# A change to a kernel

A Trainium2 kernel in Tile. Each change is traced through the code before it is run; then its result is given, and at the end why.

## The inputs

From the reference program:

~~~python
D_MODEL = 1024
BATCH = 1
SEQ = 512
DEPTH = 1
DILATED_GROUPS = ((128, 1), (512, 4), (2048, 16))
N_ATT_GROUPS = 3
ATT_HEADS_PER_GROUP = 4
ATT_HEAD_DIM = 128
ATT_WIDTH = N_ATT_GROUPS * ATT_HEADS_PER_GROUP * ATT_HEAD_DIM
ATT_OUT_WIDTH = ATT_HEADS_PER_GROUP * ATT_HEAD_DIM
ATT_Q_BLOCK = 128
ROPE_THETA = 500000.0
ROPE_DIMS = ATT_HEAD_DIM // 4
MLSTM_HEADS = 4
MLSTM_WIDTH = D_MODEL
MLSTM_HEAD_DIM = MLSTM_WIDTH // MLSTM_HEADS
MLSTM_CHUNK = 64
CONV_WIDTH = 4
D_FF = ((8 * D_MODEL // 3 + 127) // 128) * 128
RMS_EPS = 1e-6
COL_SIZES = (ATT_WIDTH, ATT_WIDTH, ATT_WIDTH, 2 * MLSTM_WIDTH, MLSTM_WIDTH, MLSTM_WIDTH,
             MLSTM_HEADS, MLSTM_HEADS, D_MODEL, D_MODEL)
IN_WIDTH = 3 * ATT_WIDTH + 4 * MLSTM_WIDTH + 2 * MLSTM_HEADS + 2 * D_MODEL
DEPTH_2 = 2
N_MIXERS = 2
N_HEADS = 16
HEAD_DIM = 64
N_KV_HEADS = 4
GROUP = N_HEADS // N_KV_HEADS
IDX_HEADS = 8
IDX_DIM = 64
TOPK_MAX = 256
Q_BLOCK = 128
ROPE_THETA_2 = 10000.0
CONV_WIDTH_2 = 3
def setup_inputs(seed=0):
    out = dict(first_inputs(seed))
    for name, value in second_inputs(seed + 1).items():
        if name != "x":
            out[name + "_2"] = value
    return out
def setup_inputs(seed=0):
    import zlib
    import numpy as np
    out = dict(_drawn_inputs(seed))
    spreads = {}
    factors = {'conv_b': 8.0,
     'mlstm_i_bias': 64.0,
     'ffn2_post_g': 3.201,
     'norm1_g_2': 6.359,
     'norm2_g_2': 8.0,
     'attn_q_norm_g_2': 8.0,
     'attn_k_norm_g_2': 8.0,
     'idx_k_ln_g_2': 8.0,
     'idx_k_ln_b_2': 8.0}
    for name, (base, spread) in spreads.items():
        noise = np.random.default_rng([zlib.crc32(name.encode()), seed]).standard_normal(out[name].shape)
        drawn = base * np.exp(spread * noise) if base else spread * noise
        out[name] = __import__('jax').numpy.asarray(drawn.astype(out[name].dtype))
    for name, factor in factors.items():
        out[name] = (out[name] * factor).astype(out[name].dtype)
    return out
~~~

## The kernel

This version passes the check below. Parts that the changes do not touch are left out, as marked.

~~~python
import math
from contextlib import ExitStack
import numpy as np
import concourse.bass as bass
import concourse.tile as tile
from concourse import mybir
from concourse._compat import with_exitstack
F32 = mybir.dt.float32
F32R = mybir.dt.float32r
BF = mybir.dt.bfloat16
I32 = mybir.dt.int32
AF = mybir.ActivationFunctionType
ALU = mybir.AluOpType
AX = mybir.AxisListType
P = 128
S = 512
D = 1024
ND = D // P
NT = S // P
DFF = 2816
EPS = 1e-6
NEG = -1e30
STAGES = ("ffn1", "mix", "ffn2", "dsa", "ffn3", "conv", "ffn4")
MIX_COLS = {}
# ... lines 25 to 29 left out
DSA_COLS = {"q": 0, "k": 1024, "v": 1280, "qi": 1536, "ki": 2048, "wi": 2112}
C_ID, C_INV, C_PERM, C_ZSEL, C_EXP, C_MASK, C_ROPC, C_ROPS, C_END = (
    0, 128, 130, 258, 458, 714, 1866, 2378, 2890)
C_KEEP = C_PERM
# ... lines 34 to 60 left out
class Weights:
    NRAW, NHL = 3, 4
    def __init__(self, nc, raw_pool, hl_pool, aside_pools, plan):
        self.nc, self.rp, self.hp, self.ap = nc, raw_pool, hl_pool, aside_pools
        self.units = []
        self.chunks = []
        for key, src, kt, cols, subs, aside in plan:
            self.chunks.append((src, kt, cols, len(self.units) + len(subs)))
            for s in subs:
                self.units.append((key, len(self.chunks) - 1, s, aside))
        self.raw = {}
        self.parts = {}
        self.n_load = self.n_split = self.n_take = self.n_done = self.n_ring = 0
        self.pool_lo = False
    def _load(self):
        src, kt, cols, _ = self.chunks[self.n_load]
        t = self.rp.tile([P, kt, cols], F32, tag="raw", name=f"raw{self.n_load}")
        self.nc.sync.dma_start(t, src)
        self.raw[self.n_load] = t
        self.n_load += 1
    def _loads(self):
        whole = 0
        if self.n_split < len(self.units):
            whole = self.units[self.n_split][1]
        else:
            whole = len(self.chunks)
        while self.n_load < min(len(self.chunks), whole + self.NRAW):
            self._load()
    def pump(self, most=None):
        nc = self.nc
        todo = len(self.units) if most is None else most
        while self.n_split < min(len(self.units), self.n_done + 2 * self.NHL) and todo:
# ... lines 93 to 100 left out
            hi, lo = (p.tile(shape, F32R, tag=t, name=f"{t}{self.n_split}") for p, t in pools)
# ... lines 102 to 108 left out
    def take(self, key):
        if self.n_split <= self.n_take:
            self.pump()
        assert self.units[self.n_take][0] == key, (self.units[self.n_take][0], key)
        got = self.parts.pop(self.n_take)
        self.n_take += 1
        return got
    def done(self):
        self.n_ring -= not self.units[self.n_done][3]
        self.n_done += 1
        self.pump()
def chunk_T(key, w, k0, kt, c0, cols, aside=False):
    src = w[k0 * P:(k0 + kt) * P, c0:c0 + cols].rearrange("(k p) c -> p k c", p=P)
    subs = [(0, kt, c, min(c + P, cols)) for c in range(0, cols, P)]
    return (key, src, kt, cols, subs, aside)
def chunk_N(key, w, k0, kt, c0, cols):
    src = w[k0 * P:(k0 + kt) * P, c0:c0 + cols].rearrange("(k p) c -> p k c", p=P)
    subs = [(k, k + 2, 0, cols) for k in range(0, kt, 2)]
    return (key, src, kt, cols, subs, False)
HALVES = ((0, 12), (12, 10))
def plan_out(key, w):
    plan = [chunk_T(key, w, 0, ND, c, 256) for c in range(0, D - 256, 256)]
    plan.append(chunk_T(key, w, 0, ND, D - 256, P))
    return plan + [chunk_T(key, w, k, ND // 2, D - P, P, True) for k in (0, ND // 2)]
def plan_ffn(n, wg, wu, wd, aside=True):
    plan = []
    for t0, nt in HALVES:
# ... lines 136 to 146 left out
def plan_mix(A):
    w = A["w_in"][0]
    C = MIX_COLS
# ... lines 150 to 156 left out
    def qk(n):
        return [chunk_T("mix", w, 0, ND, C["qk"] + o + 256 * n, 256) for o in (0, 1024)]
# ... lines 159 to 171 left out
def plan_dsa(A):
    w = A["attn_w_in_2"][0]
    C = DSA_COLS
    plan = [chunk_T("dsa", w, 0, ND, C["ki"], 72)]
    plan += [chunk_T("dsa", w, 0, ND, C["qi"] + 256 * c, 256) for c in range(2)]
    plan.append(chunk_T("dsa", w, 0, ND, C["k"], 256))
    plan += [chunk_T("dsa", w, 0, ND, C["q"] + 256 * c, 256) for c in range(4)]
    plan.append(chunk_T("dsa", w, 0, ND, C["v"], 256))
    return plan + plan_out("dsa", A["attn_w_out_2"][0])
def plan_conv(A):
    w = A["conv_w_in_2"][0]
    plan = []
    for d in range(0, ND, 2):
        for n in (1, 2, 0):
            plan.append(chunk_T("conv", w, 0, ND, D * n + P * d, 256))
    return plan + plan_out("conv", A["conv_w_out_2"][0])
@with_exitstack
def body(ctx: ExitStack, tc: tile.TileContext, A: dict, consts: bass.AP, out: bass.AP,
# ... lines 190 to 193 left out
    cp = ctx.enter_context(tc.tile_pool(name="cst", bufs=1))
    bp = ctx.enter_context(tc.tile_pool(name="big", bufs=1))
    rawp = ctx.enter_context(tc.tile_pool(name="raw", bufs=Weights.NRAW))
    hlp = ctx.enter_context(tc.tile_pool(name="hl", bufs=Weights.NHL))
    tp = ctx.enter_context(tc.tile_pool(name="tmp", bufs=4))
    sp = ctx.enter_context(tc.tile_pool(name="side", bufs=2))
    sp1 = ctx.enter_context(tc.tile_pool(name="side1", bufs=2))
    cl = ctx.enter_context(tc.tile_pool(name="col", bufs=8))
    pmm = ctx.enter_context(tc.tile_pool(name="pmm", bufs=4, space=bass.MemoryType.PSUM))
    pbg = ctx.enter_context(tc.tile_pool(name="pbg", bufs=1, space=bass.MemoryType.PSUM))
    uniq = [0]
    def nm(s):
        uniq[0] += 1
        return f"{s}_{uniq[0]}"
    def big(tag, dt=F32, shape=(P, S)):
        return bp.tile(list(shape), dt, tag=tag, name=nm(tag))
    def tmp(shape=(P, S), dt=F32):
        return tp.tile(list(shape), dt, tag="t", name=nm("t"))
    def side(tag, shape, dt=F32):
        return sp.tile(list(shape), dt, tag=tag, name=nm(tag))
    def colt(shape=(P, 4)):
        return cl.tile(list(shape), F32, tag="col", name=nm("col"))
    def pm():
        return pmm.tile([P, S], F32, tag="mm", name=nm("mm"))
    def pb(tag):
        return pbg.tile([P, 1024], F32, tag=tag, name=nm(tag))
# ... lines 220 to 225 left out
        elif st in ("ffn3", "ffn4"):
# ... lines 227 to 234 left out
    W = Weights(nc, rawp, hlp, (((sp, "ada_w"), (sp, "ada_w")), ((sp1, "wide"), (sp1, "wide"))), plan)
    xn = {}
    for j in range(NT):
        for h in range(2):
            xn[j, h] = big(f"U{2 * j + h}")
            nc.sync.dma_start(xn[j, h], A["x"][0, P * j:P * (j + 1), S * h:S * (h + 1)])
    cst = cp.tile([P, C_KEEP], F32, tag="cst", name="cst")
    nc.scalar.dma_start(cst, consts[:, 0:C_KEEP])
    ident = cst[:, C_ID:C_ID + P]
    masks = cp.tile([P, 1152], BF, tag="masks", name="masks")
    nc.gpsimd.dma_start(masks, consts[:, C_MASK:C_MASK + 1152])
    dram = ctx.enter_context(tc.tile_pool(name="dram", bufs=1, space=bass.MemoryType.DRAM))
    inv_col, sgn_col = cst[:, C_INV:C_INV + 1], cst[:, C_INV + 1:C_INV + 2]
    W.pump()
    ones = cp.tile([P, P], F32, tag="ones", name="ones")
    nc.vector.memset(ones, 1.0)
    mhalf = cp.tile([P, 4], F32, tag="mhalf", name="mhalf")
    nc.vector.memset(mhalf, -0.5)
# ... lines 253 to 255 left out
    for n in ("ffn1_pre_g", "ffn1_post_g", "mix_pre_g", "mix_post_g", "ffn2_pre_g", "ffn2_post_g",
              "mlstm_head_g", "conv_b", "norm1_g_2", "norm2_g_2", "conv_w_2"):
        a = A[n]
        if n == "conv_w_2":
            a = a[0]
        r = a.shape[0] * a.shape[1] // P
        nc.scalar.dma_start(rowsA[at:at + r, :], a.rearrange("l (r p) -> (l r) p", p=P))
        colA[n] = at
# ... lines 264 to 268 left out
    nc.scalar.dma_start(rowsB[64:72, :], A["c_2"].rearrange("l (r p) -> (l r) p", p=P))
    for i, n in enumerate(("attn_q_norm_g_2", "attn_k_norm_g_2", "idx_k_ln_g_2", "idx_k_ln_b_2")):
        for h in range(2):
            nc.scalar.dma_start(rowsB[72 + i:73 + i, 64 * h:64 * h + 64], A[n])
    gb = cp.tile([P, 1], F32, tag="gb", name="gb")
    nc.vector.memset(gb, 0.0)
    nc.scalar.dma_start(gb[0:4, :], A["mlstm_i_bias"].rearrange("o h -> h o"))
    nc.scalar.dma_start(gb[32:36, :], A["mlstm_f_bias"].rearrange("o h -> h o"))
    cA = cp.tile([P, P], F32, tag="cA", name="cA")
    cB = cp.tile([P, P], F32, tag="cB", name="cB")
    for rows, cols in ((rowsA, cA), (rowsB, cB)):
        ps = pm()
        nc.tensor.transpose(ps[:, :P], rows, ident)
        nc.vector.tensor_copy(cols, ps[:, :P])
    def gcol(n, d, n_cols=1):
        c = colA[n] + d
        return cA[:, c:c + n_cols]
    half_post = {}
    for n in ("ffn1_post_g", "ffn2_post_g"):
        half_post[n] = cp.tile([P, ND], F32, tag="h" + n, name="h" + n)
        nc.vector.tensor_scalar(half_post[n], gcol(n, 0, ND), 0.5, None, op0=ALU.mult)
    X = [big(f"X{d}") for d in range(ND)]
    table = [None]
    def act(o, i, f, **kw):
        want = "nle" if f in (AF.Exp, AF.Ln) else "silu" if f == AF.Silu else "sig" if f == AF.Sigmoid else "sin" if f == AF.Sin else None
        if want is not None and want != table[0]:
            if want == "nle":
                nc.scalar.preload_act_table_set("natural_log_exp_and_others")
            table[0] = want
        nc.scalar.activation(o, i, f, **kw)
    csilu = cp.tile([P, ND], F32, tag="csilu", name="csilu")
    act(csilu, cB[:, 64:72], AF.Silu)
    class Sums:
        def __init__(self):
            self.acc = self.r = None
            self.n = [0, 0]
            self.rest = {}
            self.work = {}
        def square(self, t, h=None):
            c = cols_of(h)
            if self.n[h or 0] == 0:
                self.acc = self.acc or side("acc", (P, S))
                sq = self.acc
            else:
                sq = side("sq", (P, S))
            nc.scalar.activation(sq[:, c], t[:, c], AF.Square)
            for i in (0, 1) if h is None else (h,):
                self.n[i] += 1
            return sq
        def add(self, t, final, eng=None, h=None, sq=None):
            c = cols_of(h)
            sq = sq or self.square(t, h)
            if final:
                self.rest[h] = sq
            elif sq is not self.acc:
                (eng or nc.vector).tensor_tensor(self.acc[:, c], self.acc[:, c], sq[:, c], op=ALU.add)
        def gather(self, h=None):
            ps = pb("B" if h else "A")
            blocks = range(NT) if h is None else range(2 * h, 2 * h + 2)
            rest = {j: self.rest.get(j // 2, self.rest.get(None)) for j in blocks}
            todo = [(j, self.acc, rest[j] is None) for j in blocks]
            todo += [(j, rest[j], True) for j in blocks if rest[j] is not None]
            for i, (j, t, stop) in enumerate(todo):
                nc.tensor.matmul(ps[:, P * j:P * (j + 1)], t[:, P * j:P * (j + 1)], ones, start=i == 0,
                                 stop=stop, skip_group_check=True)
            v, y = colt(), colt()
            c = slice(blocks[0], blocks[-1] + 1)
            nc.vector.tensor_scalar(v[:, c], ps[:, P * blocks[0]:P * blocks[-1] + 1:P], 1.0 / D, EPS,
                                    op0=ALU.mult, op1=ALU.add)
            nc.gpsimd.tensor_tensor(y[:, c], v[:, c], mhalf[:, c], op=ALU.pow)
            self.work[h] = ps, blocks, c, v, y
        def root(self, h=None):
            _, _, c, v, y = self.work[h]
            z = colt()
            self.r = self.r or colt()
            nc.vector.tensor_tensor(z[:, c], y[:, c], y[:, c], op=ALU.mult)
            nc.vector.scalar_tensor_tensor(z[:, c], v[:, c], -0.5, z[:, c], op0=ALU.mult, op1=ALU.mult)
            nc.vector.scalar_tensor_tensor(self.r[:, c], z[:, c], 1.5, y[:, c], op0=ALU.add, op1=ALU.mult)
        def spread(self, h=None):
            ps, blocks = self.work[h][:2]
            for j in blocks:
                nc.tensor.matmul(ps[:, S + P * j:S + P * (j + 1)], self.r[:, j:j + 1].to_broadcast([P, P]),
                                 ident, start=True, stop=True)
            return ps[:, S:2 * S]
    def cols_of(h):
        return slice(0, S) if h is None else slice(256 * h, 256 * h + 256)
    def mm3(ps, whi, wlo, hhi, hlo, start, stop):
        nc.tensor.matmul(ps, whi, hhi, start=start, stop=False)
        nc.tensor.matmul(ps, whi, hlo, start=False, stop=False)
        nc.tensor.matmul(ps, wlo, hhi, start=False, stop=stop)
    side_work = []
    slow_work = []
    deferred = []
    def step():
        todo, deferred[:] = deferred[:], []
        for f in todo:
            f()
        if side_work:
            try:
                next(side_work[0])
            except StopIteration:
                side_work.pop(0)
    def slow_step():
        if slow_work:
            try:
                next(slow_work[0])
            except StopIteration:
                slow_work.pop(0)
    def finish_side():
        while side_work or deferred:
            step()
    def one_T(key, rhs, m=P):
        hi, lo = W.take(key)
        ps = pm()
        n = len(rhs)
        for k in range(n):
            mm3(ps[:m], hi[:, k, :], lo[:, k, :], rhs[k][0], rhs[k][1], k == 0, k == n - 1)
        return ps
    beside = []
    def proj_T(key, n, rhs, evac, group=0, m=P, late=None, got=None, end=None):
        K = len(rhs)
        if group:
            parts = [W.take(key) for _ in range(group)]
            pss = [pm() for _ in range(group)]
            def products(c, ks, h):
                (hi, lo), ps, t = parts[c], pss[c], cols_of(h)
                for k in ks:
                    mm3(ps[:hi.shape[2], t], hi[:, k, :], lo[:, k, :], rhs[k][0][:, t], rhs[k][1][:, t],
                        k == 0, k == K - 1)
# ... lines 398 to 412 left out
            for c, ps in enumerate(pss):
                products(c, range(cut, K), 1)
                if late and c == 0:
                    late.root()
                    W.done()
                    continue
                step()
                if late and c == 1:
                    got(late.spread())
                    evac(0, pss[0])
                evac(c, ps)
                while late and len(deferred) > 1:
                    deferred.pop(0)()
                W.done()
        for c in range(group, n):
            if end and c == n - 1:
                two = [W.take(key), W.take(key)]
                def products(ps, ks, h):
                    t = cols_of(h)
                    for k in ks:
                        (hi, lo), kk = two[k // (K // 2)], k % (K // 2)
                        mm3(ps[:, t], hi[:, kk, :], lo[:, kk, :], rhs[k][0][:, t], rhs[k][1][:, t], k == 0, k == K - 1)
                last_in_halves(products, K, lambda ps, h: evac(c, ps, h), end)
                W.done()
                W.done()
# ... lines 438 to 442 left out
            slow_step()
    def last_in_halves(products, K, evac, sums):
        p0, p1 = pm(), pm()
        products(p0, range(K), 0)
        evac(p0, 0)
        products(p1, range(K // 2), 1)
        sums().gather(0)
        products(p1, range(K // 2, K), 1)
        sums().root(0)
        evac(p1, 1)
    def in_halves(sums, make, between=None):
        todo = between or [lambda: sums.gather(1), lambda: sums.root(1)]
        Rs = big("R")
        for _ in half_maker(sums, make, 0, Rs):
            if todo:
                todo.pop(0)()
        beside.append(lambda: [None for _ in half_maker(sums, make, 1, Rs)])
    def half_maker(sums, make, h, Rs):
        R = sums.spread(h)
        t = cols_of(h)
        nc.scalar.copy(Rs[:, t], R[:, t])
        made = [make(d, h, R, Rs) for d in range(ND)]
        next(made[0])
        for d in range(ND):
            if d + 1 < ND:
                next(made[d + 1])
            next(made[d])
            if d:
                next(made[d - 1], None)
            if d == ND - 1:
                next(made[d], None)
            yield
    def proj_N(key, kt, lhs, evac, mids=()):
        pss = [pm() for _ in range(NT)]
        for k0 in range(0, kt, 2):
            hi, lo = W.take(key)
# ... lines 479 to 481 left out
            for k, j in order:
                ahi, alo = lhs(k, j)
                s, e = k == 0, k == kt - 1
                nc.tensor.matmul(pss[j], ahi, hi[:, k - k0, :], start=s, stop=False)
                nc.tensor.matmul(pss[j], ahi, lo[:, k - k0, :], start=False, stop=False)
                nc.tensor.matmul(pss[j], alo, hi[:, k - k0, :], start=False, stop=e)
                if e and j < len(mids) and mids[j]:
                    mids[j]()
            step()
# ... lines 491 to 495 left out
    def split(hi, lo, src):
        nc.scalar.copy(hi, src)
        nc.vector.tensor_tensor(lo, src, hi.bitcast(F32), op=ALU.subtract)
    def h_tiles():
        return [(big(f"H{d}", F32R), big(f"L{d}", F32R)) for d in range(ND)]
    xs = [None]
    def x_square(d, h=None):
        if d == 0 and not h:
            xs[0] = Sums()
        return xs[0].square(X[d], h)
    def x_done(d, h=None, soon=True, sq=None):
        sq = sq or x_square(d, h)
        xs[0].add(X[d], d == ND - 1 and (soon or h == 1), nc.gpsimd if d < 5 or h is not None else nc.vector, h, sq)
    def gain_only(n):
        H = h_tiles()
        def make(d, h=None):
            hi, lo = H[d]
            g, t = gcol(n, d), cols_of(h)
            nc.scalar.activation(hi[:, t], X[d][:, t], AF.Copy, scale=g)
            return lambda: nc.vector.scalar_tensor_tensor(lo[:, t], X[d][:, t], g, hi.bitcast(F32)[:, t],
                                                          op0=ALU.mult, op1=ALU.subtract)
        return H, make
    def to_sbuf(ps, tag):
        t = big(tag)
        nc.scalar.copy(t, ps)
        return t
    left_over = []
    def times_norm(out, a, d, t, R, Rs):
        if d % 2:
            nc.gpsimd.tensor_tensor(out, a, Rs[:, t], op=ALU.mult)
        else:
            nc.vector.tensor_tensor(out, a, R[:, t], op=ALU.mult)
    def normed(gains, shift):
        H = h_tiles()
        def make(d, h, R, Rs):
            t = cols_of(h)
            hi, lo = H[d]
            xr = tmp()[:, t]
            times_norm(xr, X[d][:, t], d, t, R, Rs)
            yield
            nc.vector.tensor_scalar(xr, xr, gains(d), shift(d), op0=ALU.mult, op1=ALU.add)
            nc.scalar.copy(hi[:, t], xr)
            yield
            nc.vector.tensor_tensor(lo[:, t], xr, hi.bitcast(F32)[:, t], op=ALU.subtract)
        in_halves(xs[0], make, left_over)
        return H
    def ffn(key, H, late, down, end, closing=None):
        R = None
        def got(ps):
            nonlocal R
            R = to_sbuf(ps, "R")
        for half, (t0, nt) in enumerate(HALVES):
            acts = [(big(f"U{2 * i}", F32R), big(f"U{2 * i + 1}", F32R)) for i in range(nt)]
            sil = {}
            def evac(c, ps):
                q, up, i = c // 4, (c % 4) // 2, c % 2
                if not up:
                    s = tmp()
                    if late is not None:
                        nc.vector.tensor_tensor(s, ps, R, op=ALU.mult)
                        act(s, s, AF.Silu)
                    else:
                        act(s, ps, AF.Silu)
                    sil[2 * q + i] = s
                else:
                    s = sil.pop(2 * q + i)
                    nc.vector.tensor_tensor(s, s, ps, op=ALU.mult)
                    if late is not None:
                        nc.gpsimd.tensor_tensor(s, s, R, op=ALU.mult)
                    split(*acts[2 * q + i], s)
            proj_T(key, 2 * nt, H, evac, group=0 if half else 4, late=None if half else late, got=got)
            kh = nt // 2
            def products(ps, parts, ks, h=None):
                t = cols_of(h)
                for k in ks:
                    (hi, lo), kk = parts[k // kh], k % kh
                    mm3(ps[:, t], hi[:, kk, :], lo[:, kk, :], acts[k][0][:, t], acts[k][1][:, t], k == 0, k == nt - 1)
            for dp in range(0, ND - 2, 2):
                pss = [pm(), pm()]
                for part in range(2):
                    for i in range(2):
                        got = {part: W.take(key)}
                        if part and leaving:
                            give(leaving.pop(0))
                        products(pss[i], got, range(part * kh, part * kh + kh))
# ... lines 581 to 584 left out
            for d in (ND - 2, ND - 1):
                if half and end and d == ND - 1:
                    for _ in closing or ():
                        pass
                    got = [W.take(key), W.take(key)]
                    last_in_halves(lambda ps, ks, h: products(ps, got, ks, h), nt,
                                   lambda ps, h: down(half, d, ps, h), end)
                    W.done()
                    W.done()
                    break
                ps = pm()
                for part in range(2):
                    got = {part: W.take(key)}
                    if part and leaving:
                        give(leaving.pop(0))
                    products(ps, got, range(part * kh, part * kh + kh))
# ... lines 601 to 603 left out
                    slow_step()
                    if half and closing:
                        next(closing, None)
    def post_norm(F, sums, gains, more=None):
        def make(d, h, R, Rs):
            t = cols_of(h)
            times_norm(F[d][:, t], F[d][:, t], d, t, R, Rs)
            yield
            nc.vector.scalar_tensor_tensor(X[d][:, t], F[d][:, t], gains(d), X[d][:, t], op0=ALU.mult, op1=ALU.add)
            lo = more(d, h) if more else None
            square = x_square(d, h)
            yield
            if lo:
                lo()
            x_done(d, h, not more, square)
        if more:
            in_halves(sums, make)
            return
        Rs = big("U23")
        first = half_maker(sums, make, 0, Rs)
        next(first)
        sums.gather(1)
        next(first)
        sums.root(1)
        for _ in first:
            pass
        second = half_maker(sums, make, 1, Rs)
        next(second)
        next(second)
        xs[0].gather(0)
        next(second)
        xs[0].root(0)
        next(second)
        def go_on():
            next(second)
        left_over.extend([go_on] * 3 + [lambda: (next(second), next(second, None), xs[0].gather(1)),
                                        lambda: None, lambda: xs[0].root(1)])
    def ffn_block1(n, H, following):
        F = [None] * ND
        sums = Sums()
        def down(half, d, ps, h=None):
            t = cols_of(h)
            if half == 0:
                F[d] = big(f"F{d}")
                nc.scalar.copy(F[d], ps)
            else:
                nc.vector.tensor_tensor(F[d][:, t], F[d][:, t], ps[:, t], op=ALU.add)
                sums.add(F[d], d == ND - 1, nc.gpsimd if d < 5 else nc.vector, h)
        def closing():
            while slow_work:
                slow_step()
                yield
            if not following and "dsa" in stages:
                yield from modulation_end()
        ffn(n, H, xs[0], down, lambda: sums, closing())
        H, make = gain_only(following) if following else (None, None)
        hp = half_post[f"{n}_post_g"]
        post_norm(F, sums, lambda d: hp[:, d:d + 1], make)
        return H
    arow = cp.tile([P, P], F32, tag="arow", name="arow")
    modc = cp.tile([P, 96], F32, tag="modc", name="modc")
    gsc = cp.tile([P, 4, ND], F32, tag="gsc", name="gsc")
    def modulation(layers=(0, 1)):
        todo = [(layer, cg, k) for layer in layers for cg in range(8) for k in range(ND)]
        loaded = {}
        def load(i):
            if i < len(todo):
                layer, cg, k = todo[i]
                loaded[i] = side("ada_w", (P, 768))
                nc.gpsimd.dma_start(loaded[i], A["ada_w_2"][layer, k * P:(k + 1) * P, 768 * cg:768 * (cg + 1)])
        waiting = []
        def reduce(layer, cg, acc):
            ps = pb("A")
            nc.tensor.matmul(ps[0:1, 0:512], ones[:, 0:1], acc[:, 0:512], start=True, stop=True)
            nc.tensor.matmul(ps[0:1, 512:768], ones[:, 0:1], acc[:, 512:768], start=True, stop=True)
            for h in range(2):
                row = side("sq", (P, S))
                nc.scalar.copy(row[0:1, 0:384], ps[0:1, 384 * h:384 * (h + 1)])
                r0 = 48 * layer + 6 * cg + 3 * h
                nc.sync.dma_start(arow[r0:r0 + 3, :], row[0:1, 0:384])
        load(0)
        for i, (layer, cg, k) in enumerate(todo):
            load(i + 1)
            w = loaded.pop(i)
            if k == 0:
                acc = sp1.tile([P, 768], F32, tag="wide", name=nm("wide"))
                nc.vector.tensor_scalar(acc, w, csilu[:, 0:1], None, op0=ALU.mult)
            else:
                nc.vector.scalar_tensor_tensor(acc, w, csilu[:, k:k + 1], acc, op0=ALU.mult, op1=ALU.add)
            if k == 3 and waiting:
                reduce(*waiting.pop())
            if k == ND - 1:
                waiting.append((layer, cg, acc))
            yield
        while waiting:
            reduce(*waiting.pop())
    def modulation_end():
        br = tmp((96, P))
        nc.sync.dma_start(br, A["ada_b_2"].rearrange("l (r p) -> (l r) p", p=P))
        nc.vector.tensor_tensor(br, arow[0:96], br, op=ALU.add)
        yield
        ps = pm()
        nc.tensor.transpose(ps[:, 0:96], br, ident[0:96, 0:96])
        nc.vector.tensor_copy(modc, ps[:, 0:96])
        for layer in range(2):
            for i, n in enumerate(("norm1_g_2", "norm2_g_2")):
                sc = modc[:, 48 * layer + 24 * i + 8:48 * layer + 24 * i + 16]
                nc.vector.scalar_tensor_tensor(gsc[:, 2 * layer + i, :], sc, 1.0,
                                               gcol(n, ND * layer, ND), op0=ALU.add, op1=ALU.mult)
    def mod(layer, what, d):
        c = 48 * layer + 8 * what + d
        return modc[:, c:c + 1]
    def ada_norm(layer, i):
        return normed(lambda d: gsc[:, 2 * layer + i, d:d + 1], lambda d: mod(layer, 3 * i, d))
    def gated(layer, i):
        def add(d, ps, h=None):
            t = cols_of(h)
            nc.vector.scalar_tensor_tensor(X[d][:, t], ps[:, t], mod(layer, 3 * i + 2, d), X[d][:, t],
                                           op0=ALU.mult, op1=ALU.add)
        return add
    final_stage = stages[-1]
    leaving = []
    def give(d):
        ps = pb("B")
        for j in range(NT):
            nc.tensor.transpose(ps[:, P * j:P * (j + 1)], X[d][:, P * j:P * (j + 1)], ident)
        o = tmp((P, NT, P))
        nc.scalar.copy(o, ps[:, 0:S])
        nc.sync.dma_start(out[0, :, P * d:P * (d + 1)].rearrange("(j p) c -> p j c", p=P), o)
    def ffn_block2(key, layer, is_last):
        H = ada_norm(layer, 1)
        add = gated(layer, 1)
        def down(half, d, ps, h=None):
            add(d, ps, h)
            if half:
                if is_last:
                    leaving.append(d)
                else:
                    x_done(d, h)
        ffn(key, H, None, down, None if is_last else lambda: xs[0])
        while leaving:
            give(leaving.pop(0))
    def conv_block(layer):
        H = ada_norm(layer, 0)
        add = gated(layer, 0)
        Z = [(big(f"U{2 * i}", F32R), big(f"U{2 * i + 1}", F32R)) for i in range(ND)]
        hold = {}
        def evac(c, ps):
            dp, what, i = c // 6, (c % 6) // 2, c % 2
            d = 2 * dp + i
            if what == 0:
                hold[i] = tmp()
                nc.scalar.copy(hold[i], ps)
            elif what == 1:
                t = hold[i]
                nc.vector.tensor_tensor(t, t, ps, op=ALU.mult)
                y = tmp()
                c0 = colA["conv_w_2"]
                w = [cA[:, c0 + ND * j + d:c0 + ND * j + d + 1] for j in range(3)]
                nc.scalar.activation(y, t, AF.Copy, scale=w[2])
                nc.vector.scalar_tensor_tensor(y[:, 1:], t[:, :S - 1], w[1], y[:, 1:], op0=ALU.mult, op1=ALU.add)
                nc.vector.scalar_tensor_tensor(y[:, 2:], t[:, :S - 2], w[0], y[:, 2:], op0=ALU.mult, op1=ALU.add)
                hold[i] = y
            else:
                y = hold.pop(i)
                nc.vector.tensor_tensor(y, y, ps, op=ALU.mult)
                split(*Z[d], y)
        proj_T("conv", 24, H, evac, group=4)
        def evac_out(d, ps, h=None):
            add(d, ps, h)
            x_done(d, h)
        proj_T("conv", ND, Z, evac_out, end=lambda: xs[0])
    def rstd_wide(out, v, t, scale, bias):
        act(t, v, AF.Ln, scale=scale, bias=bias)
        act(out, t, AF.Exp, scale=-0.5)
    def mixer(H, following):
        xsum = xs[0]
        keep = dram.tile([ND, P, S], F32, name="keep_x")
# ... lines 782 to 784 left out
        acol = cp.tile([P, NT, 4], F32, tag="acol", name="acol")
        gates_out = {}
        def gate_rows():
# ... lines 788 to 810 left out
            M = t2[0:4]
# ... lines 812 to 824 left out
        R = None
        rcol = cp.tile([P, 2, 4], F32, tag="rcol", name="rcol")
        def norms(ps):
            nonlocal R
            R = to_sbuf(ps, "R")
            for d in range(ND):
                nc.sync.dma_start(keep[d], X[d])
            nc.vector.tensor_copy(rcol[:, 0], xsum.r)
            ps = pb("B")
            for r in range(4):
                nc.tensor.transpose(ps[:, P * r:P * (r + 1)], R[:, r:S:4], ident)
            nc.vector.tensor_copy(rcol[:, 1], ps[:, 0:S:P])
# ... lines 837 to 839 left out
        QK = {}
        def att_heads(hh):
# ... lines 842 to 861 left out
            def transposed(pr):
                ps = pb("B")
                for b in range(6):
                    nc.tensor.transpose(ps[:, P * b:P * (b + 1)], pr[:, P * b:P * (b + 1)], ident)
                pt = sp1.tile([P, 768], F32, tag="wide", name=nm("wide"))
                nc.scalar.copy(pt, ps[:, 0:768])
                return ps[:, 768:896], pt
            def values(r, ps, pt):
                vs = [va[0, x] for x in range(4)] + [va[1, r], va[2, r]]
                for b, v in enumerate(vs):
                    nc.tensor.matmul(ps, v[:, vc], pt[:, P * b:P * (b + 1)], start=(b == 0), stop=(b == 5))
                hi, lo = att[hh]
                nc.scalar.copy(hi[:, r:S:4], ps)
                nc.vector.tensor_tensor(lo[:, r:S:4], ps, hi.bitcast(F32)[:, r:S:4], op=ALU.subtract)
# ... lines 876 to 908 left out
            def evac(c, ps, hh=hh):
                t = QK[hh][c]
                nc.vector.tensor_tensor(t.rearrange("p (r n) -> p n r", r=4), ps.rearrange("p (n r) -> p n r", r=4),
                                        R.rearrange("p (n r) -> p n r", r=4), op=ALU.mult)
                x1 = t[0:32]
                t1, t2 = tmp(), side("sq", (P, S))
                nc.vector.stream_shuffle(t2[0:32], x1, [(i + 16) % 32 for i in range(32)])
                nc.gpsimd.tensor_tensor(t1[0:32], x1, ropc[0:32], op=ALU.mult)
                nc.gpsimd.tensor_tensor(t2[0:32], t2[0:32], rops[0:32], op=ALU.mult)
                deferred.append(lambda: nc.vector.tensor_tensor(x1, t1[0:32], t2[0:32], op=ALU.add))
# ... lines 919 to 926 left out
        def evac_ga(d, ps):
            part[d] = big(f"X{d}")
            nc.vector.tensor_tensor(part[d], ps, R, op=ALU.mult)
        proj_T("mix", ND, H, evac_ga)
        def att_gates():
            for d in range(ND):
                act(part[d], part[d], AF.Sigmoid)
                if d % 4 == 3:
                    yield
        side_work.append(att_gates())
        qk = {}
        def qk_tile(n, i, is_k):
            o = 4 * n + i + 2 * is_k
            return big(f"U{o}" if o < 12 else f"U{o + 8}")
        def evac_qk(n):
            def evac(c, ps):
                is_k, i = c // 2, c % 2
                t = 8 * is_k + 2 * n + i
                x, y = tmp(), qk_tile(n, i, is_k)
                w = [cB[:, 16 * j + t:16 * j + t + 1] for j in range(4)]
                b = gcol("conv_b", t)
                nc.vector.tensor_tensor(x, ps, R, op=ALU.mult)
                nc.scalar.activation(y, x, AF.Identity, scale=w[3], bias=b)
                for sh in (1, 2, 3):
                    nc.vector.scalar_tensor_tensor(y[:, sh:], x[:, :S - sh], w[3 - sh], y[:, sh:],
                                                   op0=ALU.mult, op1=ALU.add)
                qk[n, is_k, i] = y
# ... lines 954 to 982 left out
            def score(ps, o, j):
                for i in range(2):
                    nc.tensor.matmul(ps[:, o:o + S - P * j], k[i][:, P * j:P * (j + 1)], q[i][:, P * j:],
                                     start=(i == 0), stop=(i == 1))
            def weigh(t, ps):
                nc.vector.scalar_tensor_tensor(t, ps, 1.0 / 16.0, t, op0=ALU.mult, op1=ALU.mult)
# ... lines 989 to 1046 left out
        def sig(c, ps):
            s = gated_by[c] = tmp()
            nc.vector.tensor_tensor(s, ps, R, op=ALU.mult)
            act(s, s, AF.Sigmoid)
        proj_T("mix", ND, att, lambda d, ps: nc.vector.tensor_tensor(part[d], part[d], ps, op=ALU.mult))
        ML = [None] * ND
# ... lines 1053 to 1061 left out
            def tag(j, is_k):
                o = 4 * n + j + 2 * is_k
                return f"U{o}" if o < 12 else f"U{o + 8}"
# ... lines 1065 to 1072 left out
            def evac_ml(c, ps):
                d = dp + c
                s = gated_by.pop(c)
                nc.vector.tensor_tensor(s, s, ps, op=ALU.mult)
                e = nc.vector if d >= ND - 2 else nc.gpsimd
                e.tensor_tensor(part[d], part[d], s, op=ALU.add)
            def merge(some):
                for d in some:
                    merged[d] = (big(f"H{d}", F32R), big(f"L{d}", F32R))
                    split(*merged[d], part[d])
                    X[d] = big(f"X{d}")
                    nc.sync.dma_start(X[d], keep[d])
# ... lines 1085 to 1088 left out
        F = [None] * ND
        sums = Sums()
        def evac_out(d, ps, h=None):
            t = cols_of(h)
            if not h:
                F[d] = big(f"F{d}")
            nc.scalar.copy(F[d][:, t], ps[:, t])
            sums.add(F[d], d == ND - 1, nc.gpsimd if d < 5 else nc.vector, h)
        proj_T("mix", ND, merged, evac_out, group=4, end=lambda: sums)
        H, make = gain_only(following) if following else (None, None)
# ... lines 1099 to 1110 left out
        for _ in range(6):
# ... lines 1112 to 1117 left out
        for o, turn, add in ((cos, 0.25, math.pi / 2), (sin, 0.0, 0.0)):
# ... lines 1119 to 1132 left out
    def newton(y, v, scale, t):
        nc.vector.tensor_tensor(t, y, y, op=ALU.mult)
        nc.vector.scalar_tensor_tensor(t, v, -0.5 * scale, t, op0=ALU.mult, op1=ALU.mult)
        nc.vector.scalar_tensor_tensor(y, t, 1.5, y, op0=ALU.add, op1=ALU.mult)
    def dsa_block(layer):
        some = sp1.tile([P, 768], F32, tag="wide", name="dsa_consts")
        nc.scalar.dma_start(some[:, 0:C_MASK - C_ZSEL], consts[:, C_ZSEL:C_MASK])
        H = ada_norm(layer, 0)
        cos, sin = trig["cos"], trig["sin"]
        wscale = 8.0 ** -0.5 * 64.0 ** -0.5
        def rope(raw, n=P, then=None):
            t = tmp()[0:n]
            for a in range(0, n, 64):
                nc.sync.dma_start(t[a:a + 32], raw[a + 32:a + 64])
                nc.sync.dma_start(t[a + 32:a + 64], raw[a:a + 32])
            nc.gpsimd.tensor_tensor(raw, raw, cos[0:n], op=ALU.mult)
            def rest():
                nc.gpsimd.tensor_tensor(t, t, sin[0:n], op=ALU.mult)
                nc.vector.tensor_tensor(raw, raw, t, op=ALU.add)
                if then:
                    deferred.append(then)
            deferred.append(rest)
        QI = [big(f"U{i}") for i in range(4)]
        kiA, kiB = big("U4"), big("U5")
        KZ = [(big(f"U{6 + 2 * g}"), big(f"U{7 + 2 * g}")) for g in range(4)]
# ... lines 1158 to 1160 left out
        def evac_qi(c, ps):
            nc.scalar.copy(QI[c], ps)
            rope(QI[c])
        ready = []
        wcol = cp.tile([P, P], F32, tag="arow", name="wcol")[:, 0:8 * NT].rearrange("p (j h) -> p j h", h=8)
        def evac_ki(c, ps):
# ... lines 1167 to 1169 left out
            def rest():
# ... lines 1171 to 1179 left out
                nc.scalar.activation(v, x, AF.Square)
                def more():
                    p2 = pb("A")[:, 0:S]
                    nc.tensor.matmul(p2[0:64], ones[0:64, 0:64], v, start=True, stop=True)
                    nc.vector.tensor_scalar(v, p2[0:64], 1.0 / 64, EPS, op0=ALU.mult, op1=ALU.add)
                    act(y, v, AF.Ln)
                    act(y, y, AF.Exp, scale=-0.5)
                    newton(y, v, 1.0, side("acc", (P, S))[0:64])
                    nc.vector.tensor_tensor(x, x, y, op=ALU.mult)
                    nc.vector.tensor_scalar(x, x, cB[0:64, 74:75], cB[0:64, 75:76], op0=ALU.mult, op1=ALU.add)
                    def last():
                        nc.scalar.copy(kiA[0:64], x)
                        nc.scalar.copy(kiB[64:128], x)
                        ready.append(True)
                    rope(x, 64, last)
# ... lines 1195 to 1201 left out
        TAKEN = -3e38
# ... lines 1203 to 1251 left out
        def squares(t, ps, start, stop):
            sq = side("acc", (P, S))
            nc.scalar.activation(sq, ps, AF.Square)
            def add():
                nc.tensor.matmul(ss[0:20, 0:S] if t >= 2 else ss[0:20, S:2 * S], zsel[:, t, :], sq,
                                 start=start, stop=stop)
            deferred.append(lambda: deferred.append(add))
        kraw = [big("F5"), big("F0")]
        def evac_k(c, ps):
# ... lines 1261 to 1264 left out
            def rest():
                v, y = tmp()[0:4], sp1.tile([P, 768], F32, tag="wide", name=nm("wide"))[0:4, 0:S]
# ... lines 1267 to 1269 left out
                newton(y, v, 1.0, tmp()[0:4])
                def more():
                    for t in range(2):
                        p1 = pm()
                        nc.tensor.matmul(p1, kexp[t], y, start=True, stop=True)
                        o = kraw[t]
                        nc.vector.tensor_tensor(o, o, p1, op=ALU.mult)
                        def last(t=t, o=o):
                            for i, (a, b) in ((0, KZ[2 * t]), (1, KZ[2 * t + 1])):
                                nc.scalar.copy(a[0:64], o[64 * i:64 * i + 64])
                                nc.scalar.copy(b[64:128], o[64 * i:64 * i + 64])
                        rope(o, then=last)
# ... lines 1282 to 1286 left out
        Q = [big(f"U{14 + i}") for i in range(8)]
        def evac_q(c, ps):
            nc.scalar.activation(Q[c], ps, AF.Copy, scale=cB[:, 72:73])
            squares(2 + c, ps, c == 0, c == 7)
            rope(Q[c])
        V = [big("F6"), big("F7")]
        def evac_v(c, ps):
            raw = tmp()
            nc.scalar.copy(raw, ps)
            def rest():
                pt = pm()
                for j in range(NT):
                    nc.tensor.transpose(pt[:, P * j:P * (j + 1)], raw[:, P * j:P * (j + 1)], ident)
                for jj in range(2):
                    nc.scalar.copy(V[jj].rearrange("p (j c) -> p j c", j=2)[:, :, P * c:P * (c + 1)],
                                   pt[:, 256 * jj:256 * (jj + 1)].rearrange("p (j c) -> p j c", j=2))
            deferred.append(rest)
# ... lines 1304 to 1307 left out
        ps = pm()
# ... lines 1309 to 1316 left out
        O = [(big(f"H{i}", F32R), big(f"L{i}", F32R)) for i in range(8)]
# ... lines 1318 to 1339 left out
        def transposed(u):
            j, hp = units[u]
            n = P * (j + 1)
            ps = pb("AB"[u % 2])
            trans[u] = []
            for i, pr in enumerate(probs.pop(u)):
                for b in range(j + 1):
                    nc.tensor.transpose(ps[:, S * i + P * b:S * i + P * (b + 1)], pr[:, P * b:P * (b + 1)], ident)
            for i in range(2):
                pt = side("ada_w", (P, 768)) if i else sp1.tile([P, 768], F32, tag="wide", name=nm("wide"))
                nc.scalar.copy(pt[:, 0:n], ps[:, S * i:S * i + n])
                trans[u].append(pt)
# ... lines 1352 to 1376 left out
        add = gated(layer, 0)
        def evac_out(d, ps, h=None):
            add(d, ps, h)
            x_done(d, h)
        proj_T("dsa", ND, O, evac_out, group=4, end=lambda: xs[0])
    pre = {"ffn1": "ffn1_pre_g", "mix": "mix_pre_g", "ffn2": "ffn2_pre_g"}
    H, make = gain_only(pre[stages[0]]) if stages[0] in pre else (None, None)
    for d in range(ND):
        ps = pm()
# ... lines 1386 to 1393 left out
        for _ in modulation(mod_layers):
# ... lines 1395 to 1398 left out
    for n, st in enumerate(stages):
        following = pre.get(stages[n + 1]) if n + 1 < len(stages) else None
        if st in ("ffn1", "ffn2"):
# ... lines 1402 to 1405 left out
            H = ffn_block1(st, H, following)
        elif st == "mix":
            H = mixer(H, following)
# ... lines 1409 to 1431 left out
_INS = ['x', 'ffn1_pre_g', 'ffn1_w_gate', 'ffn1_w_up', 'ffn1_w_down', 'ffn1_post_g', 'mix_pre_g',
# ... lines 1433 to 1438 left out
def build(inputs, first=0, last=len(STAGES)):
    import concourse.bacc as bacc
    nc = bacc.Bacc("TRN2", target_bir_lowering=False, num_devices=1)
    arrays, A = {}, {}
    for name in _INS:
        a = np.ascontiguousarray(inputs[name])
        arrays[f"in_{name}_dram"] = a
        A[name] = nc.dram_tensor(f"in_{name}_dram", a.shape, mybir.dt.from_np(a.dtype), kind="ExternalInput").ap()
    arrays["consts_dram"] = shape_constants()
    consts = nc.dram_tensor("consts_dram", arrays["consts_dram"].shape, F32, kind="ExternalInput").ap()
    out = nc.dram_tensor("out_0_dram", (1, S, D), F32, kind="ExternalOutput").ap()
# ... lines 1450 to 1452 left out
def kernel(**inputs):
    from concourse.bass_utils import run_bass_kernel_spmd
    nc, arrays = build(inputs)
    r = run_bass_kernel_spmd(nc, [arrays], core_ids=[0])
    return r.results[0]["out_0_dram"]
~~~

## The check

Each version is built for the chip and then run in the instruction-level simulator with its race detector on. The run must end, and the outputs must be finite and agree with the reference within bounds. A version can fail by a data race, a semaphore race, a deadlock, NaN or inf, wrong values, a read of memory that it has not written, or a refusal by the build. The simulator fills memory that was never written with NaN and refuses most reads of bytes that still belong to an earlier tile. Tile gives a tile its slot at its first write; tiles of one tag take their slots in the order in which the code first writes them, while other ready work may be reordered; a deadlock over slots is found when the kernel is built. The race detector takes semaphore waits and drains, with what follows from them, as order. Queue order serves between TensorE's matmuls and transposes, except in the row-tile case below; on another engine it does not order a compute instruction's write after an earlier compute instruction's read, whatever the distance. It also counts as data races, when nothing orders them, two engines on one PSUM bank and 32-partition quadrant, reads included; two matmuls from different row tiles of one tiling mode into one bank and quadrant; and two Pool instructions in which different Q7 cores both read or both write the same 16 partitions, the cores being counted from each operand's start partition. A wait on an engine's compute instruction covers its earlier compute instructions. Most reads of SBUF or PSUM bytes last written under another tensor's name are refused, padding included.

## Change 1, to the kernel above

~~~diff
--- before.py
+++ after.py
@@ -275,11 +275,11 @@
     nc.scalar.dma_start(gb[0:4, :], A["mlstm_i_bias"].rearrange("o h -> h o"))
     nc.scalar.dma_start(gb[32:36, :], A["mlstm_f_bias"].rearrange("o h -> h o"))
     cA = cp.tile([P, P], F32, tag="cA", name="cA")
-    cB = cp.tile([P, P], F32, tag="cB", name="cB")
+    cB = cp.tile([P, 76], F32, tag="cB", name="cB")
     for rows, cols in ((rowsA, cA), (rowsB, cB)):
         ps = pm()
         nc.tensor.transpose(ps[:, :P], rows, ident)
-        nc.vector.tensor_copy(cols, ps[:, :P])
+        nc.vector.tensor_copy(cols, ps[:, :cols.shape[1]])
     def gcol(n, d, n_cols=1):
         c = colA[n] + d
         return cA[:, c:c + n_cols]
@@ -299,8 +299,9 @@
     csilu = cp.tile([P, ND], F32, tag="csilu", name="csilu")
     act(csilu, cB[:, 64:72], AF.Silu)
     class Sums:
-        def __init__(self):
+        def __init__(self, idle=False):
             self.acc = self.r = None
+            self.idle = pm() if idle else None
             self.n = [0, 0]
             self.rest = {}
             self.work = {}
@@ -318,19 +319,26 @@
         def add(self, t, final, eng=None, h=None, sq=None):
             c = cols_of(h)
             sq = sq or self.square(t, h)
-            if final:
+            if self.idle and h == 0:
+                self.to_columns(self.idle, [(j, sq, final) for j in (0, 1)], sq is self.acc)
+            elif final:
                 self.rest[h] = sq
             elif sq is not self.acc:
                 (eng or nc.vector).tensor_tensor(self.acc[:, c], self.acc[:, c], sq[:, c], op=ALU.add)
+        def to_columns(self, ps, todo, start=True):
+            for i, (j, t, stop) in enumerate(todo):
+                nc.tensor.matmul(ps[:, P * j:P * (j + 1)], t[:, P * j:P * (j + 1)], ones, start=start and i == 0,
+                                 stop=stop, skip_group_check=True)
         def gather(self, h=None):
-            ps = pb("B" if h else "A")
             blocks = range(NT) if h is None else range(2 * h, 2 * h + 2)
             rest = {j: self.rest.get(j // 2, self.rest.get(None)) for j in blocks}
             todo = [(j, self.acc, rest[j] is None) for j in blocks]
             todo += [(j, rest[j], True) for j in blocks if rest[j] is not None]
-            for i, (j, t, stop) in enumerate(todo):
-                nc.tensor.matmul(ps[:, P * j:P * (j + 1)], t[:, P * j:P * (j + 1)], ones, start=i == 0,
-                                 stop=stop, skip_group_check=True)
+            if self.idle and h == 0:
+                ps = self.idle
+            else:
+                ps = pb("B" if h else "A")
+                self.to_columns(ps, todo)
             v, y = colt(), colt()
             c = slice(blocks[0], blocks[-1] + 1)
             nc.vector.tensor_scalar(v[:, c], ps[:, P * blocks[0]:P * blocks[-1] + 1:P], 1.0 / D, EPS,
@@ -346,6 +354,8 @@
             nc.vector.scalar_tensor_tensor(self.r[:, c], z[:, c], 1.5, y[:, c], op0=ALU.add, op1=ALU.mult)
         def spread(self, h=None):
             ps, blocks = self.work[h][:2]
+            if ps is self.idle:
+                ps = pb("A")
             for j in blocks:
                 nc.tensor.matmul(ps[:, S + P * j:S + P * (j + 1)], self.r[:, j:j + 1].to_broadcast([P, P]),
                                  ident, start=True, stop=True)
@@ -451,12 +461,19 @@
         sums().root(0)
         evac(p1, 1)
     def in_halves(sums, make, between=None):
-        todo = between or [lambda: sums.gather(1), lambda: sums.root(1)]
+        todo = [lambda: sums.gather(1), lambda: sums.root(1)]
         Rs = big("R")
+        def second():
+            for _ in half_maker(sums, make, 1, Rs):
+                pass
+        if between:
+            beside.extend([lambda: None] * 3 + todo + [second])
+            todo = between
+        else:
+            beside.append(second)
         for _ in half_maker(sums, make, 0, Rs):
             if todo:
                 todo.pop(0)()
-        beside.append(lambda: [None for _ in half_maker(sums, make, 1, Rs)])
     def half_maker(sums, make, h, Rs):
         R = sums.spread(h)
         t = cols_of(h)
@@ -499,9 +516,9 @@
     def h_tiles():
         return [(big(f"H{d}", F32R), big(f"L{d}", F32R)) for d in range(ND)]
     xs = [None]
-    def x_square(d, h=None):
+    def x_square(d, h=None, idle=False):
         if d == 0 and not h:
-            xs[0] = Sums()
+            xs[0] = Sums(idle)
         return xs[0].square(X[d], h)
     def x_done(d, h=None, soon=True, sq=None):
         sq = sq or x_square(d, h)
@@ -611,7 +628,7 @@
             yield
             nc.vector.scalar_tensor_tensor(X[d][:, t], F[d][:, t], gains(d), X[d][:, t], op0=ALU.mult, op1=ALU.add)
             lo = more(d, h) if more else None
-            square = x_square(d, h)
+            square = x_square(d, h, not more)
             yield
             if lo:
                 lo()
@@ -636,8 +653,7 @@
         next(second)
         def go_on():
             next(second)
-        left_over.extend([go_on] * 3 + [lambda: (next(second), next(second, None), xs[0].gather(1)),
-                                        lambda: None, lambda: xs[0].root(1)])
+        left_over.extend([go_on] * 3 + [lambda: (next(second), next(second, None))])
     def ffn_block1(n, H, following):
         F = [None] * ND
         sums = Sums()
@@ -661,6 +677,7 @@
         post_norm(F, sums, lambda d: hp[:, d:d + 1], make)
         return H
     arow = cp.tile([P, P], F32, tag="arow", name="arow")
+    brow = []
     modc = cp.tile([P, 96], F32, tag="modc", name="modc")
     gsc = cp.tile([P, 4, ND], F32, tag="gsc", name="gsc")
     def modulation(layers=(0, 1)):
@@ -690,17 +707,20 @@
                 nc.vector.tensor_scalar(acc, w, csilu[:, 0:1], None, op0=ALU.mult)
             else:
                 nc.vector.scalar_tensor_tensor(acc, w, csilu[:, k:k + 1], acc, op0=ALU.mult, op1=ALU.add)
+            if (layer, cg, k) == (1, 6, 0):
+                brow.append(big("U22", F32, (96, P)))
+                nc.gpsimd.dma_start(brow[0], A["ada_b_2"].rearrange("l (r p) -> (l r) p", p=P))
             if k == 3 and waiting:
                 reduce(*waiting.pop())
             if k == ND - 1:
                 waiting.append((layer, cg, acc))
             yield
+        yield
         while waiting:
             reduce(*waiting.pop())
     def modulation_end():
         br = tmp((96, P))
-        nc.sync.dma_start(br, A["ada_b_2"].rearrange("l (r p) -> (l r) p", p=P))
-        nc.vector.tensor_tensor(br, arow[0:96], br, op=ALU.add)
+        nc.vector.tensor_tensor(br, arow[0:96], brow[0], op=ALU.add)
         yield
         ps = pm()
         nc.tensor.transpose(ps[:, 0:96], br, ident[0:96, 0:96])
~~~

### Trace

1. The hunks, in order.
- `cB` shrinks from [P,128] to [P,76], and its copy takes `ps[:, :cols.shape[1]]`.
- `Sums` gains `idle`, a `pm()` tile (tag "mm", 4 slots, one bank each).
- `add` with `h == 0` and `idle` set multiplies at once through `to_columns`. `gather` then reads `idle`, and `spread` takes `pb("A")` only then.
- `in_halves` puts `gather(1)`, `root(1)` and `second` into `beside` when `between` is non-empty.
- `x_square` passes `idle`, and `post_norm` passes `not more`.
- `left_over` shrinks to four entries.
- `brow` is a (96,P) tile under tag "U22", filled by a Pool-queue DMA at (1, 6, 0). It replaces the sync DMA into `br`.
- `modulation` gets one extra `yield` before its last `reduce`.

2. `cB`. The printed reads are `cB[:, 64:72]`, `16 * j + t` with j at most 3 and t at most 15 (so 63), `72:73`, `74:75` and `75:76`. The last row loaded is `rowsB[72 + i:73 + i` with i = 3, which is row 75. For `cA`, `cols.shape[1]` is 128, so its copy is unchanged. The transpose still writes 128 columns of `ps`, and 76 are read. `evac_k` is partly left out. The only loaded row that no printed line reads is 73, which lies inside the tile. No printed index leaves it.

3. Who gets `idle`? In `post_norm`, `x_square(d, h, not more)` with `more` None (ffn2 before dsa) and d = 0, h = 0 builds `Sums(True)`. With h = 1 the test `d == 0 and not h` is false, so the same object stays. ffn1 and mix pass a `make`, hence False, and `x_done` with `sq` None also gives False. Truth tests on tiles already occur in `self.acc or side(...)`.

4. Accumulation by hand.
- d = 0, h = 0: `n[0]` is 0, so `sq` is `acc` and ScalarE writes `acc[:, 0:256]`. `to_columns` issues j = 0 with `start=True` and j = 1 with `start=False`. The Trainium skill's PSUM page says the first-matmul flag clears the bits of the whole bank in the written quadrants, and that a matmul without it overwrites where the bit is clear. Columns 128:256 are therefore overwritten.
- d = 3: `sq` is a "sq" tile and `start` is False, so both column blocks accumulate.
- d = 7: `x_done` gets `soon = not more = True`, so `final` is True and `stop` is set.

Each of the eight squares enters once. No second start falls in that bank, because the bank belongs to `idle` alone.

5. Is anything lost or doubled? Nothing is put in `rest[0]`, so `gather(0)` computes a `todo` of `acc` entries but does not issue it. It reads `ps[:, 0:129:128]`, columns 0 and 128, both written. For h = 1, `n[1]` is 0 at d = 0, so `acc[:, 256:512]` is written first, then Pool adds the squares for d = 1 to 6 and `rest[1]` holds d = 7. `gather(1)` covers j = 2 and 3 from `acc` and then from `rest[1]`. The sums are complete.

6. `spread(0)`: `ps is self.idle` takes a new `pb("A")` and writes columns 512:768. `half_maker` reads only `R[:, t]` with t = 0:256 of `ps[:, S:2 * S]`, the same columns. For a non-idle `Sums`, `ps is None` is false. For h = 1, `work[1]` holds "B", and columns 768:1024 are written and read. Every byte read has a writer under its own name.

7. Can the "mm" slots lock? `idle` takes a slot at the first `to_columns` matmul and frees it after the VectorE read in `gather(0)`. Between those, `post_norm` calls only `gather` and `spread` (`pb`) and elementwise work. `p0` and `p1` and the `pm()` of `modulation_end` are written earlier, and the dsa group takes its `pm()` tiles after `gather(0)`. Nothing holds a slot while waiting for a later `idle` read.

8. Tags A and B. ffn2's own `sums` uses "A" for half 0 and "B" for half 1, through `spread`. `xs[0]` now takes "A" at the dsa `spread(0)`, after `xs[0].gather(0)` in `post_norm` and with ffn2's `first` finished. "B" is taken at the moved `gather(1)`, after the fourth `left_over` entry has finished `second`. Its spread follows in the same list. The single slots are handed on in code order.

9. The moved work. `left_over` has four entries, and `half_maker` yields 8 times, so all four are popped on trips 0 to 3. Trip 3 finishes the h = 1 halves: `post_norm` advances `second` four times, `go_on` three more, then `next(second)` makes the eighth yield and `next(second, None)` the end. `square` for d = 7 precedes `gather(1)`. `beside` gets three no-ops, `gather(1)`, `root(1)` and `second`, in an order matching their data flow.

10. Is all of `beside` consumed before H's second half is read? The consumer is not printed; `proj_T` lines 398 to 412 are left out. One `pop` in total would leave H columns 256:512 unwritten, whereas a loop over the list, or a pop per trip with enough trips, would run all six. The padding no-ops only make sense for a paced loop. This stays an open risk and not a finding.

11. `acc` and `rest[1]` now live until the later `gather(1)`. "sq" has 2 slots and "acc" 2. In the printed dsa code the next users are `squares` and the `newton` scratch, in the evacuations of the dsa projections and what they defer, so neither is written ahead of `gather(1)` if step 10 holds. `xs[0].r` sits in "col" until the second spread, and no other column tile is asked for in between except those of `gather(1)` and `root(1)`.

12. `brow` in U22. ffn2's half 0 has nt = 12, so `acts` covers U0 to U23, U22 included. Half 1 has nt = 10 and covers U0 to U19. A first write before half 0's U22 would deadlock, since `modulation_end` reads `brow` in half 1. The closing generator's `while slow_work` drains all work in each of ffn1 and ffn2, so it cannot be carried into the mixer. Which layers each block appends is left out. With layer 1 alone in ffn2, (1, 6, 0) is trip 48. The printed half-0 projection gives 20 trips at one per `slow_step()`, and even the 16 more from the down part leave it in half 1, after U22's last use.

13. If both layers ran in ffn1, the mixer's `qk_tile` with n = 3 (o = 14, U22) would block on `brow`. The `layers` parameter and the per-block drain point against that. `post_norm` uses U23, not U22.

14. The read: `tensor_tensor(br, arow[0:96], brow[0])` has both SBUF inputs starting at partition 0. The DMA fills all 96 × 128 values, and `arow` is filled by the last `reduce`, which the extra `yield` delays by one trip. The drain loop still runs it before `modulation_end`. The Pool DMA waits on half-0 matmuls, which are earlier work.

15. Weighing. The arithmetic, bits, slots and indices all close. The riskiest new access is the h = 1 read of H after the longer `beside` list; `beside.extend([lambda: None] * 3 + todo + [second])` gives the right order, but its consumer is unseen. The U22 timing comes second, closed by the nt = 10 half. The forecast is a pass.

Verdict before the run: it passes the check (chance of passing: 79 in 100).

### Result

The version passed the check.

## Why change 1 passed

A near version read memory that it had not written, or went out of bounds:

~~~text
RuntimeError: Attempt to read data for psum tensor mm_1146_10909 (id: 322) accessed memory that's potentially conflicting with
  - mm_1132_10766 (line 217, id: 317)
~~~

From that version to this one:

~~~diff
--- before.py
+++ after.py
@@ -321,5 +321,5 @@
             sq = sq or self.square(t, h)
             if self.idle and h == 0:
-                self.to_columns(self.idle, [(j, sq, final) for j in (0, 1)], self.n[0] == 1)
+                self.to_columns(self.idle, [(j, sq, final) for j in (0, 1)], sq is self.acc)
             elif final:
                 self.rest[h] = sq
~~~

The easiest break is the first matmul of each idle bank. `half_maker` staggers three stages: at its trip d = 1 it runs `next(made[d])`, which squares block 1, before `next(made[d - 1], None)`, which reaches `add` for block 0. Each `square` raises `self.n[0]`, so `add` for block 0 already sees 2, and no later call sees 1.

The near version's `self.n[0] == 1` is therefore false at every `add`, and no matmul into `idle` carries a start. By the skill's PSUM page, a matmul without that flag adds wherever an earlier matmul left the written bit set. The bank comes from `pm()` and had held other "mm" tiles. The message fits: a read for `mm_1146_10909` met bytes of `mm_1132_10766`. That the first is the idle tile is likely; the message does not say so.

The passing `sq is self.acc` is tied to the tile, not to a count. `square` returns `acc` only for block 0, however late its `add` comes. `to_columns` then starts at j = 0 alone, which clears the bank's bits in the written quadrants; j = 1 overwrites its clear columns, and blocks 1 to 7 accumulate. On the chip, the near version would by that page add stale sums without an error (not run).

The trace in hindsight. The forecast was right. Step 4 decided it: it ties the start to `sq` being `acc` at block 0 and finds no second start in the bank. It does not mention that block 0's `add` follows block 1's square, which is the lag that broke the near version; its conclusion does not depend on that order.



The pass settles for the simulator the open doubt of step 10, where the consumer of `beside` is left out and its pacing was guessed. It also settles those of steps 12 and 13, where the layers given to each block are left out, and of step 11, which rested partly on step 10. It settles nothing about the chip.

To carry over. When a matmul's start flag comes from a counter or from an object's identity in staggered generator code, list the order in which the counter is raised and the flag is read. Where accumulation groups stay open together in one bank and quadrant, on disjoint columns and without a VectorE memset of the region to 0 first, check that exactly the first matmul there gets the start.
